# A change to a kernel

A Trainium2 kernel in Tile. Each change is traced through the code before it is run; then its result is given, and at the end why.

## The inputs

From the reference program:

~~~python
D_MODEL = 1024
BATCH = 1
SEQ = 1024
DEPTH = 1
SSM_D_INNER = D_MODEL
SSM_HEAD_DIM = 64
SSM_HEADS = SSM_D_INNER // SSM_HEAD_DIM
SSM_GROUPS = 4
SSM_STATE = 128
SSM_CONV = 4
SSM_CHUNK = 128
SSM_CONV_DIM = SSM_D_INNER + 2 * SSM_GROUPS * SSM_STATE
ATT_D = D_MODEL
ATT_HEAD_DIM = 64
ATT_HEADS = ATT_D // ATT_HEAD_DIM
ATT_BLOCK = 128
RMS_EPS = 1e-6
IN_SPLITS = (SSM_D_INNER, SSM_CONV_DIM, SSM_HEADS, ATT_D, ATT_D, ATT_D, ATT_HEADS, ATT_D, D_MODEL, D_MODEL)
IN_COLS = SSM_D_INNER + SSM_CONV_DIM + SSM_HEADS + 4 * ATT_D + ATT_HEADS + 2 * D_MODEL
kernel_name = 'hybrid_ssd_fox_gated_merge'
_drawn_inputs = setup_inputs
def setup_inputs(seed: int = 0) -> dict:
    key = jax.random.key(seed)
    ks = jax.random.split(key, 16)
    f32 = jnp.float32
    nl = DEPTH
    nrm = jax.random.normal
    x = nrm(ks[0], (BATCH, SEQ, D_MODEL), f32)
    pre_norm_g = 1.0 + 0.05 * nrm(ks[1], (nl, D_MODEL), f32)
    w_in = nrm(ks[2], (nl, D_MODEL, IN_COLS), f32) * D_MODEL ** -0.5
    conv_w = nrm(ks[3], (nl, SSM_CONV, SSM_CONV_DIM), f32) * SSM_CONV ** -0.5
    conv_b = 0.02 * nrm(ks[4], (nl, SSM_CONV_DIM), f32)
    dt0 = jnp.exp(jax.random.uniform(ks[5], (nl, SSM_HEADS), f32, minval=math.log(1e-3), maxval=math.log(1e-1)))
    dt_bias = dt0 + jnp.log(-jnp.expm1(-dt0))
    a_log = jnp.log(jax.random.uniform(ks[6], (nl, SSM_HEADS), f32, minval=1.0, maxval=16.0))
    d_skip = 1.0 + 0.1 * nrm(ks[7], (nl, SSM_HEADS), f32)
    ssm_norm_g = 1.0 + 0.05 * nrm(ks[8], (nl, SSM_D_INNER), f32)
    fgate_b = jax.random.uniform(ks[9], (nl, ATT_HEADS), f32, minval=1.0, maxval=4.0)
    w_branch_ssm = nrm(ks[10], (nl, SSM_D_INNER, D_MODEL), f32) * SSM_D_INNER ** -0.5
    w_branch_att = nrm(ks[11], (nl, ATT_D, D_MODEL), f32) * ATT_D ** -0.5
    w_out = nrm(ks[12], (nl, D_MODEL, D_MODEL), f32) * D_MODEL ** -0.5
    post_norm_g = 1.0 + 0.05 * nrm(ks[13], (nl, D_MODEL), f32)
    return {'x': x, 'pre_norm_g': pre_norm_g, 'w_in': w_in, 'conv_w': conv_w, 'conv_b': conv_b,
            'dt_bias': dt_bias, 'a_log': a_log, 'd_skip': d_skip, 'ssm_norm_g': ssm_norm_g,
            'fgate_b': fgate_b, 'w_branch_ssm': w_branch_ssm, 'w_branch_att': w_branch_att,
            'w_out': w_out, 'post_norm_g': post_norm_g}
def setup_inputs(seed=0):
    import zlib
    import numpy as np
    out = dict(_drawn_inputs(seed))
    spreads = {}
    factors = {'conv_b': 2.977}
    for name, (base, spread) in spreads.items():
        noise = np.random.default_rng([zlib.crc32(name.encode()), seed]).standard_normal(out[name].shape)
        drawn = base * np.exp(spread * noise) if base else spread * noise
        out[name] = __import__('jax').numpy.asarray(drawn.astype(out[name].dtype))
    for name, factor in factors.items():
        out[name] = (out[name] * factor).astype(out[name].dtype)
    return out
~~~

## The kernel

This version passes the check below. Parts that the changes do not touch are left out, as marked.

~~~python
import itertools
from contextlib import ExitStack
import concourse.bass as bass
from concourse import mybir
from concourse._compat import with_exitstack
from concourse.masks import make_identity
F32 = mybir.dt.float32
F32R = mybir.dt.float32r
BF16 = mybir.dt.bfloat16
AF = mybir.ActivationFunctionType
ALU = mybir.AluOpType
AX = mybir.AxisListType
PSUM = bass.MemoryType.PSUM
P = 128
T = 1024
D = 1024
NK = D // P
KH = NK // 2
NT = T // P
HALF = 512
NG = 4
HEADS = 16
EPS = 1e-6
NEG = -1.0e30
# ... lines 25 to 44 left out
def _interleave(main, main_cost, fill, fill_cost):
    done = [0.0, 0.0]
    gens = [main, fill]
    cost = [main_cost, max(fill_cost, 1e-9)]
    live = [True, True]
    while any(live):
        w = 0 if done[0] / cost[0] <= done[1] / cost[1] else 1
        if not live[w]:
            w = 1 - w
        try:
            done[w] += next(gens[w])
        except StopIteration:
            live[w] = False
            done[w] = 1e9
def _chain(*gens):
    for g in gens:
        yield from g
def _run(gen):
    for _ in gen:
        pass
def half(ch):
    return slice(ch * HALF, (ch + 1) * HALF)
@with_exitstack
def hybrid_layer(ctx: ExitStack, tc, a, out):
    nc = tc.nc
    const = ctx.enter_context(tc.tile_pool(name="const", bufs=1))
    gp = ctx.enter_context(tc.tile_pool(name="gp", bufs=4))
    ident = const.tile([P, P], F32, name="ident")
    make_identity(nc, ident)
    onesr = const.tile([P, P], F32R, name="onesr")
    ones = onesr.bitcast(F32)
    nc.vector.memset(ones, 1.0)
    tri = const.tile([P, P], F32, name="tri")
    nc.gpsimd.affine_select(tri, ones, [[1, P]], ALU.is_ge, 0.0, base=0, channel_multiplier=-1)
    stri = const.tile([P, P], F32, name="stri")
# ... lines 80 to 84 left out
    preg = cst[:, 80:88]
    ng = cst[:, 88:96]
    dsk = cst[:, 96:104]
    alog = cst[:, 104:120]
    bdf = cst[0:32, 120:121]
    epst = const.tile([P, 1], F32, name="epst")
    nc.vector.memset(epst, EPS)
    warm = const.tile([P, 1], F32, name="warm")
    nc.scalar.activation(warm, epst, AF.Sqrt)
# ... lines 94 to 100 stand in the diff
    gs_dram = tc.dram_tile([NK, P, T], F32, name="gs_dram")
    ga_dram = tc.dram_tile([NK, P, T], F32, name="ga_dram")
    qh_dram = tc.dram_tile([NK, P, T], F32, name="qh_dram")
    ql_dram = tc.dram_tile([NK, P, T], F32, name="ql_dram")
    kh_dram = tc.dram_tile([NK, P, T], F32, name="kh_dram")
    kl_dram = tc.dram_tile([NK, P, T], F32, name="kl_dram")
    v_dram = tc.dram_tile([NK, P, NT, P], F32, name="v_dram")
    ys_dram = tc.dram_tile([NK, P, T], F32, name="ys_dram")
    ya_dram = tc.dram_tile([NK, P, T], F32, name="ya_dram")
# ... lines 110 to 120 stand in the diff
    xp = phase_a.enter_context(tc.tile_pool(name="xp", bufs=1))
    XOPS = ("b11", "b21", "-b22", "t1", "-t2", "t3", "t4")
    xop = {
        n: tuple(xp.tile([P, KH, HALF], F32R, name=f"x{i}{part}") for part in "hl") for i, n in enumerate(XOPS)
    }
    def column_halves(key):
        if key[0] == "v":
            quad, j = divmod(key[1], 2)
            return [a["wv"][quad, h][:, :, j * P : (j + 1) * P] for h in range(2)]
        u = a["wu"][_UNIT[key]]
        return [u[:, 0:KH, :], u[:, KH:NK, :]]
    class Pair:
# ... lines 133 to 135 left out
        def load(self, names):
            for n in names:
                t = wp.tile([P, KH, P], F32, tag="raw", bufs=6, name="raw")
                nc.sync.dma_start(t, column_halves(self.keys[int(n[1]) - 1])[int(n[2]) - 1])
                self.raw[n] = t
# ... lines 141 to 146 left out
            t = wp.tile([P, KH, P], F32, tag="sum", bufs=2, name="sum")
# ... lines 148 to 181 left out
        def give(self, unit, ch, ps, s=None, how=None):
# ... lines 183 to 242 left out
        def through(self, pair):
            last = max(n for n, (p, _) in enumerate(self.steps) if p is pair)
            while self.at <= last:
                self.step()
                yield 2.75
    def tanh_gate(dram, i):
        t = {}
        def dst(ch):
            t[ch] = small()
            return t[ch]
        def post(ch):
            nc.scalar.activation(t[ch], t[ch], AF.Tanh, scale=0.5)
            nc.sync.dma_start(dram[i, :, half(ch)], t[ch])
        return dst, post
    def silu_gate(dram, i):
        t = {}
        def dst(ch):
            t[ch] = small()
            return t[ch]
        def post(ch):
            th = small()
            nc.scalar.activation(th, t[ch], AF.Tanh, scale=0.5)
            nc.vector.scalar_tensor_tensor(th, th, 1.0, t[ch], ALU.add, ALU.mult)
            nc.sync.dma_start(dram[i, :, half(ch)], th)
        return dst, post
    def parts(hdram, ldram, i, scale):
        t = {}
        def dst(ch):
            t[ch] = small()
            return t[ch]
        def post(ch):
            hi = small()
            nc.scalar.activation(hi.bitcast(F32R), t[ch], AF.Copy, scale=scale)
            nc.vector.scalar_tensor_tensor(t[ch].bitcast(F32R), t[ch], scale, hi, ALU.mult, ALU.subtract)
# ... lines 277 to 290 stand in the diff
        df = [prop.tile([32, HALF], F32, name=f"df{n}") for n in range(2)]
        def tiles_of(hf):
            tiles = []
            for j in range(4):
                t = hf * 4 + j
                xt = pro.tile([P, D], F32, tag="xt", bufs=4, name="xt")
                nc.sync.dma_start(xt, a["x"][t * P : (t + 1) * P, :])
                sqt = pro.tile([P, D], BF16, tag="sqt", bufs=1, name="sqt")
                nc.scalar.activation(sqt, xt, AF.Square, accum_out=ss[:, t : t + 1])
                nc.scalar.activation(rstd[:, t : t + 1], ss[:, t : t + 1], AF.Sqrt, bias=epst, scale=1.0 / D)
# ... lines 301 to 304 left out
        def turned(tiles, k):
            pt = prop.tile([P, HALF], F32, tag="pt", bufs=2, name="pt")
# ... lines 307 to 309 left out
        def put(name, j, src, sign=1.0):
# ... lines 311 to 316 left out
        tiles = tiles_of(0)
# ... lines 318 to 322 left out
        tiles = tiles_of(1)
        for j in range(KH):
            hi2 = []
            for k in (j, j + KH):
                pt = turned(tiles, k)
# ... lines 328 to 332 left out
            t1 = small()
            nc.vector.tensor_tensor(t1, b12, b11, ALU.subtract)
            put("t1", j, t1)
            t2 = small()
            nc.vector.tensor_tensor(t2, b22, t1, ALU.subtract)
            put("-t2", j, t2, -1.0)
            t3 = small()
            nc.vector.tensor_tensor(t3, b22, b12, ALU.subtract)
            put("t3", j, t3)
# ... lines 342 to 430 stand in the diff
                if "u" not in st:
                    st["u"] = sp.tile([P, T + 4], F32, tag="u", bufs=2, name="u")
                    nc.vector.memset(st["u"][:, 0:3], 0.0)
                return st["u"][:, 3 + ch * HALF : 3 + (ch + 1) * HALF]
            def chunk(ch):
                if name not in groups[g]:
                    tag = name[0:2] if name[0] == "x" else name
                    groups[g][name] = sp.tile([P, T], F32, tag=tag, bufs=2 if name[0] == "x" else 1, name=name)
                d = groups[g][name][:, half(ch)]
                u, o = st["u"], ch * HALF
                nc.scalar.activation(
                    d, u[:, o + 3 : o + 3 + HALF], AF.Identity, scale=cw[:, tile_idx, 3:4],
                    bias=cb[:, tile_idx : tile_idx + 1],
# ... lines 444 to 464 left out
                tr = pp.tile([P, HALF], F32, tag="tr", bufs=2, name="tr_v")
# ... lines 466 to 471 left out
        def ssd(g):
            xs, bt, ct = [groups[g][f"xs{j}"] for j in range(2)], groups[g]["bt"], groups[g]["ct"]
# ... lines 474 to 476 left out
            for c in range(NT):
                cs = slice(c * P, (c + 1) * P)
                csb = sp.tile([P, 4, P], F32, tag="csb", bufs=2, name="csb")
                nc.sync.dma_start(csb, cs_dram[hs, cs].unsqueeze(0).to_broadcast([P, 4, P]))
                tr = pp.tile([P, HALF], F32, tag="tr", bufs=2, name="tr")
                nc.tensor.transpose(tr[:, 0:P], xs[0][:, cs], ident)
                nc.tensor.transpose(tr[:, P : 2 * P], xs[1][:, cs], ident)
                xdt = sp.tile([P, 4, 64], F32, tag="xdt", bufs=2, name="xdt")
                nc.vector.tensor_tensor(
                    xdt, tr[:, 0 : 2 * P].rearrange("p (h d) -> p h d", h=4),
                    dtn[:, c, hs].unsqueeze(2).to_broadcast([P, 4, 64]), ALU.mult,
                )
                nc.tensor.matmul(tr[:, 3 * P :], bt[:, cs], ct[:, cs], start=True, stop=True)
                cbm = sp.tile([P, P], F32, tag="cbm", bufs=2, name="cbm")
# ... lines 491 to 501 stand in the diff
                    nc.scalar.activation(ce, csb, AF.Exp)
                    nc.gpsimd.tensor_tensor(ce, ce, ct[:, cs].unsqueeze(1).to_broadcast([P, 4, P]), ALU.mult)
                if c < NT - 1:
                    nc.tensor.transpose(tr[:, 2 * P : 3 * P], bt[:, cs], ident)
                    bn = sp.tile([P, P], F32, tag="bn", bufs=2, name="bn")
                    nc.scalar.activation(bn, tr[:, 2 * P : 3 * P], AF.Copy)
                    xe = sp.tile([P, 4, 64], F32, tag="xe", bufs=1, name="xe")
                    nc.gpsimd.tensor_tensor(
                        xe, xdt, tend[:, c, hs].unsqueeze(2).to_broadcast([P, 4, 64]), ALU.mult
                    )
                    st = pp.tile([P, 4, 64], F32, tag="st", bufs=1, name="st")
# ... lines 513 to 546 left out
        def gate_and_norm(g):
            xs = [groups[g][f"xs{j}"] for j in range(2)]
            for ch in range(2):
                sl = half(ch)
                sq = []
                for j in range(2):
                    z = small()
                    nc.sync.dma_start(z, zg_dram[2 * g + j, :, sl])
                    nc.vector.tensor_tensor(xs[j][:, sl], xs[j][:, sl], z, ALU.mult)
                    nc.scalar.activation(z, xs[j][:, sl], AF.Square)
                    sq.append(z)
                nc.vector.tensor_tensor(sq[0], sq[0], sq[1], ALU.add)
# ... lines 559 to 577 stand in the diff
        for g in range(NG):
            inputs.append((
                Pair((("b", g), ("c", g)), (conv(g, "bt", 8 + g), conv(g, "ct", 12 + g))),
                Pair(
                    (("x", 2 * g), ("x", 2 * g + 1)),
                    tuple(conv(g, f"xs{j}", 2 * g + j) for j in range(2)),
                ),
# ... lines 585 to 779 stand in the diff
            def evac(ch, sl, ps, i=i):
                msr = small("msr")
                nc.sync.dma_start(msr, ms_dram[i, :, sl])
                m = small("m")
                nc.sync.dma_start(m, ga_dram[i, :, sl])
                nc.vector.scalar_tensor_tensor(m, m, 1.0, ps, ALU.add, ALU.mult)
                nc.vector.tensor_tensor(m, m, msr, ALU.add)
# ... lines 787 to 794 stand in the diff
        wol = fp.tile([P, NK - 3, D], F32R, name="wol")
        for k in range(3, NK):
            raw = wq.tile([P, D], F32, tag="raw", name="raw")
            nc.sync.dma_start(raw, a["wo"][k * P : (k + 1) * P, :])
            nc.scalar.activation(woh[:, k - 3, :], raw, AF.Copy)
            nc.vector.tensor_tensor(wol[:, k - 3, :], raw, woh[:, k - 3, :], ALU.subtract)
            wo.append((woh[:, k - 3, :], wol[:, k - 3, :]))
        postg = fp.tile([P, D], F32, name="postg")
        nc.gpsimd.dma_start(postg, a["postg"])
        def out_mm(po, t, k, chs=(0, 1)):
            tsl = slice(t * P, (t + 1) * P)
            wh, wl = wo[k]
            for ch in chs:
                sl = half(ch)
# ... lines 809 to 816 left out
            sq = fp.tile([P, HALF], F32, tag="sq", bufs=2, name="sq")
# ... lines 818 to 885 left out
~~~

## The check

Each version is built for the chip and then run in the instruction-level simulator with its race detector on. The run must end, and the outputs must be finite and agree with the reference within bounds. A version can fail by a data race, a semaphore race, a deadlock, NaN or inf, wrong values, a read of memory that it has not written, or a refusal by the build. The simulator fills memory that was never written with NaN and refuses most reads of bytes that still belong to an earlier tile. Tile gives a tile its slot at its first write; tiles of one tag take their slots in the order in which the code first writes them, while other ready work may be reordered; a deadlock over slots is found when the kernel is built.

## Change 1, to the kernel above

~~~diff
--- before.py
+++ after.py
@@ -94,7 +94,10 @@
     eps4 = const.tile([P, 1], F32, name="eps4")
     nc.vector.memset(eps4, 4.0 * EPS)
     nc.vector.tensor_scalar(cst[:, 0:80], cst[:, 0:80], 0.5, None, ALU.mult)
-    f_dram = tc.dram_tile([HEADS, 2, T], F32, name="f_dram")
+    f_dram = tc.dram_tile([HEADS, T], F32, name="f_dram")
+    st_dram = tc.dram_tile([NK, 4, T], F32, name="st_dram")
+    r_dram = tc.dram_tile([NG, T], F32, name="r_dram")
+    rr_dram = tc.dram_tile([NG, T], F32, name="rr_dram")
     cs_dram = tc.dram_tile([HEADS, T], F32, name="cs_dram")
     zg_dram = tc.dram_tile([NK, P, T], F32, name="zg_dram")
     za_dram = tc.dram_tile([NK, P, T], F32, name="za_dram")
@@ -110,11 +113,7 @@
     ms_dram = tc.dram_tile([NK, P, T], F32, name="ms_dram")
     def small(name="th"):
         return gp.tile([P, HALF], F32, tag="th", name=name)
-    dtn = const.tile([P, NT, 32], F32, name="dtn")
-    da = const.tile([P, NT, HEADS], F32, name="da")
-    tend = const.tile([P, NT, HEADS], F32, name="tend")
-    cdec = const.tile([P, NT, HEADS], F32, name="cdec")
-    cscol = const.tile([P, NT, HEADS], F32, name="cscol")
+    nfcol = const.tile([P, NT, HEADS], F32, name="nfcol")
     phase_a = ExitStack()
     wp = phase_a.enter_context(tc.tile_pool(name="wp", bufs=1))
     pj = phase_a.enter_context(tc.tile_pool(name="pj", bufs=1, space=PSUM))
@@ -277,14 +276,11 @@
             nc.sync.dma_start(hdram[i, :, half(ch)], hi)
             nc.sync.dma_start(ldram[i, :, half(ch)], t[ch])
         return dst, post
-    df_scope = ExitStack()
-    dfp = df_scope.enter_context(tc.tile_pool(name="dfp", bufs=1, reuse_waits="tile"))
-    wdf = dfp.tile([P, NK, 32], F32, name="wdf")
-    nc.sync.dma_start(wdf, a["wdf"])
-    dft = dfp.tile([32, T], F32, name="dft")
-    with tc.tile_pool(name="pro", bufs=1, reuse_waits="tile") as pro, tc.tile_pool(
-        name="prop", bufs=1, space=PSUM, reuse_waits="tile"
+    with tc.tile_pool(name="pro", bufs=1, reuse_waits="tile", side="right") as pro, tc.tile_pool(
+        name="prop", bufs=1, space=PSUM, reuse_waits="tile", side="right"
     ) as prop:
+        wdf = pro.tile([P, NK, 32], F32, name="wdf")
+        nc.scalar.dma_start(wdf, a["wdf"])
         ss = pro.tile([P, NT], F32, name="ss")
         rstd = pro.tile([P, NT], F32, name="rstd")
         low = pro.tile([P, NK, HALF], F32, name="low")
@@ -342,89 +338,100 @@
             nc.vector.tensor_tensor(t2, t2, b21, ALU.subtract)
             put("t4", j, t2)
             put("-b22", j, b22, -1.0)
+        dft = [small("dft") for n in range(2)]
         for n in range(2):
-            nc.scalar.activation(dft[:, half(n)], df[n], AF.Identity, bias=bdf)
-    def dt_and_f(pool, pp):
-        fc = pool.tile([HEADS, T], F32, name="fc")
-        fr = pool.tile([HEADS, 2, T], F32, name="fr")
-        csr = pool.tile([HEADS, T], F32, name="csr")
-        u = pool.tile([P, NT, 32], F32, name="u")
-        zz = pool.tile([P, NT, 32], F32, name="zz")
-        z2 = pool.tile([P, NT, 32], F32, name="z2")
-        w_ea = pool.tile([P, 256 + HEADS], F32, name="w_ea")
-        w = w_ea[:, 0:256].rearrange("p (c h) -> p c h", c=NT)
-        ea = w_ea[:, 256:]
-        nc.vector.tensor_scalar(ea, alog, -1.0, None, ALU.mult)
-        pt = pp.tile([P, HALF], F32, tag="tr", bufs=2, name="pt_df")
-        for c in range(NT):
-            nc.tensor.transpose(pt[:, c * 32 : (c + 1) * 32], dft[:, c * P : (c + 1) * P], ident[0:32, 0:32])
-        nc.vector.tensor_copy(u, pt[:, 0 : NT * 32].rearrange("p (c h) -> p c h", c=NT))
-        nc.vector.scalar_tensor_tensor(w, u, -1.0, u, ALU.mult, ALU.max)
-        nc.scalar.activation(w_ea, w_ea, AF.Exp, scale=-1.0)
-        nc.vector.tensor_scalar(zz, w, 2.0, None, ALU.add)
-        nc.vector.reciprocal(zz, zz)
-        nc.vector.tensor_tensor(zz, zz, w, ALU.mult)
-        nc.vector.tensor_tensor(z2, zz, zz, ALU.mult)
-        nc.vector.tensor_scalar(w, z2, 1.0 / 17.0, 1.0 / 15.0, ALU.mult, ALU.add)
-        for n in (13, 11, 9, 7, 5, 3, 1):
-            nc.vector.tensor_tensor(w, w, z2, ALU.mult)
-            nc.vector.tensor_scalar(w, w, 1.0 / n, None, ALU.add)
-        nc.vector.tensor_tensor(w, w, zz, ALU.mult)
-        nc.vector.tensor_scalar(z2[:, :, 0:16], u[:, :, 0:16], 0.0, None, ALU.max)
-        nc.vector.tensor_scalar(z2[:, :, 16:32], u[:, :, 16:32], 0.0, None, ALU.min)
-        nc.vector.scalar_tensor_tensor(
-            dtn[:, :, 0:16], w[:, :, 0:16], 2.0, z2[:, :, 0:16], ALU.mult, ALU.add
-        )
-        nc.vector.scalar_tensor_tensor(
-            dtn[:, :, 16:32], w[:, :, 16:32], -2.0, z2[:, :, 16:32], ALU.mult, ALU.add
-        )
-        nc.vector.scalar_tensor_tensor(
-            da, dtn[:, :, 0:16], -1.0, ea.unsqueeze(1).to_broadcast([P, NT, HEADS]), ALU.mult, ALU.mult
-        )
-        daf = da.rearrange("p c h -> p (c h)")
-        pe_ = pp.tile([P, HALF], F32, tag="tr", bufs=2, name="pt_te")
-        nc.tensor.matmul(pe_[:, 0:P], stri, daf, start=True, stop=True)
-        nc.tensor.matmul(pe_[:, P : 2 * P], ones, daf, start=True, stop=True)
-        nc.tensor.matmul(pe_[:, 2 * P : 3 * P], tri, daf, start=True, stop=True)
-        nc.scalar.activation(tend, pe_[:, 0:P].rearrange("p (c h) -> p c h", c=NT), AF.Exp)
-        nc.scalar.activation(cdec, pe_[:, P : 2 * P].rearrange("p (c h) -> p c h", c=NT), AF.Exp)
-        nc.scalar.activation(cscol, pe_[:, 2 * P : 3 * P].rearrange("p (c h) -> p c h", c=NT), AF.Copy)
-        for ch in range(2):
-            pc = pp.tile([P, HALF], F32, tag="tr", bufs=2, name="pt_cs")
-            for j in range(4):
-                nc.tensor.matmul(pc[0:HEADS, j * P : (j + 1) * P], da[:, ch * 4 + j, :], tri, start=True, stop=True)
-            nc.scalar.activation(csr[:, half(ch)], pc[0:HEADS, :], AF.Copy)
-        nc.sync.dma_start(cs_dram, csr)
-        for ch in range(2):
-            pf = pp.tile([P, HALF], F32, tag="tr", bufs=2, name="pt_f")
-            for j in range(4):
-                c = ch * 4 + j
-                nc.tensor.matmul(
-                    pf[0:HEADS, j * P : (j + 1) * P], dtn[:, c, 16:32], tri, start=True, stop=True
+            nc.scalar.activation(dft[n][0:32, :], df[n], AF.Identity, bias=bdf)
+    with tc.tile_pool(name="ssm", bufs=1, reuse_waits="tile", side="right") as sp, tc.tile_pool(
+        name="ssmp", bufs=1, space=PSUM, reuse_waits="tile", side="right"
+    ) as pp:
+        dtn = sp.tile([P, NT, 32], F32, name="dtn")
+        da = sp.tile([P, NT, HEADS], F32, name="da")
+        tend = sp.tile([P, NT, HEADS], F32, name="tend")
+        cdec = sp.tile([P, NT, HEADS], F32, name="cdec")
+        cscol = sp.tile([P, NT, HEADS], F32, name="cscol")
+        groups = [{} for _ in range(NG)]
+        def dt_and_f(pool):
+            fc = pool.tile([P, T], F32, tag="xs", bufs=2, name="fc")[0:HEADS, :]
+            csr = pool.tile([P, T], F32, tag="xs", bufs=2, name="csr")[0:HEADS, :]
+            pair = [
+                pool.tile([P, 4, P], F32, tag="csb", bufs=2, name="t").rearrange("p a b -> p (a b)") for _ in range(2)
+            ]
+            u, zz, z2, w = (
+                pair[n][:, o : o + 256].rearrange("p (c h) -> p c h", c=NT) for n in range(2) for o in (0, 256)
+            )
+            ea = pool.tile([P, HEADS], F32, name="ea")
+            nc.scalar.activation(ea, alog, AF.Exp)
+            pt = pp.tile([P, HALF], F32, tag="tr", bufs=2, name="pt_df")
+            for c in range(NT):
+                nc.tensor.transpose(
+                    pt[:, c * 32 : (c + 1) * 32], dft[c // 4][0:32, (c % 4) * P : (c % 4 + 1) * P], ident[0:32, 0:32]
                 )
-            for j in range(4):
-                c = ch * 4 + j
-                if c == 0:
-                    nc.vector.tensor_copy(fc[:, 0:P], pf[0:HEADS, 0:P])
-                else:
-                    nc.vector.tensor_scalar(
-                        fc[:, c * P : (c + 1) * P], pf[0:HEADS, j * P : (j + 1) * P],
-                        fc[:, c * P - 1 : c * P], None, ALU.add,
+            nc.vector.tensor_copy(u, pt[:, 0 : NT * 32].rearrange("p (c h) -> p c h", c=NT))
+            nc.vector.scalar_tensor_tensor(w, u, -1.0, u, ALU.mult, ALU.max)
+            nc.scalar.activation(w, w, AF.Exp, scale=-1.0)
+            nc.vector.tensor_scalar(zz, w, 2.0, None, ALU.add)
+            nc.vector.reciprocal(zz, zz)
+            nc.vector.tensor_tensor(zz, zz, w, ALU.mult)
+            nc.vector.tensor_tensor(z2, zz, zz, ALU.mult)
+            yield 3.0
+            nc.vector.tensor_scalar(w, z2, 1.0 / 17.0, 1.0 / 15.0, ALU.mult, ALU.add)
+            for n in (13, 11, 9, 7, 5, 3, 1):
+                nc.vector.tensor_tensor(w, w, z2, ALU.mult)
+                nc.vector.tensor_scalar(w, w, 1.0 / n, None, ALU.add)
+            nc.vector.tensor_tensor(w, w, zz, ALU.mult)
+            yield 3.0
+            nc.vector.tensor_scalar(z2[:, :, 0:16], u[:, :, 0:16], 0.0, None, ALU.max)
+            nc.vector.tensor_scalar(z2[:, :, 16:32], u[:, :, 16:32], 0.0, None, ALU.min)
+            nc.vector.scalar_tensor_tensor(
+                dtn[:, :, 0:16], w[:, :, 0:16], 2.0, z2[:, :, 0:16], ALU.mult, ALU.add
+            )
+            nc.vector.scalar_tensor_tensor(
+                dtn[:, :, 16:32], w[:, :, 16:32], -2.0, z2[:, :, 16:32], ALU.mult, ALU.add
+            )
+            nc.vector.scalar_tensor_tensor(
+                da, dtn[:, :, 0:16], -1.0, ea.unsqueeze(1).to_broadcast([P, NT, HEADS]), ALU.mult, ALU.mult
+            )
+            yield 3.0
+            daf = da.rearrange("p c h -> p (c h)")
+            pe_ = pp.tile([P, HALF], F32, tag="tr", bufs=2, name="pt_te")
+            nc.tensor.matmul(pe_[:, 0:P], stri, daf, start=True, stop=True)
+            nc.tensor.matmul(pe_[:, P : 2 * P], ones, daf, start=True, stop=True)
+            nc.tensor.matmul(pe_[:, 2 * P : 3 * P], tri, daf, start=True, stop=True)
+            nc.scalar.activation(tend, pe_[:, 0:P].rearrange("p (c h) -> p c h", c=NT), AF.Exp)
+            nc.scalar.activation(cdec, pe_[:, P : 2 * P].rearrange("p (c h) -> p c h", c=NT), AF.Exp)
+            nc.scalar.activation(cscol, pe_[:, 2 * P : 3 * P].rearrange("p (c h) -> p c h", c=NT), AF.Copy)
+            for ch in range(2):
+                pc = pp.tile([P, HALF], F32, tag="tr", bufs=2, name="pt_cs")
+                for j in range(4):
+                    nc.tensor.matmul(pc[0:HEADS, j * P : (j + 1) * P], da[:, ch * 4 + j, :], tri, start=True, stop=True)
+                nc.scalar.activation(csr[:, half(ch)], pc[0:HEADS, :], AF.Copy)
+                yield 3.0
+            nc.sync.dma_start(cs_dram, csr)
+            for ch in range(2):
+                pf = pp.tile([P, HALF], F32, tag="tr", bufs=2, name="pt_f")
+                for j in range(4):
+                    c = ch * 4 + j
+                    nc.tensor.matmul(
+                        pf[0:HEADS, j * P : (j + 1) * P], dtn[:, c, 16:32], tri, start=True, stop=True
                     )
-        nc.vector.tensor_scalar(fr[:, 0, :].bitcast(F32R), fc, -1.0, None, ALU.mult)
-        nc.vector.scalar_tensor_tensor(
-            fr[:, 1, :].bitcast(F32R), fc, -1.0, fr[:, 0, :], ALU.mult, ALU.subtract
-        )
-        nc.sync.dma_start(f_dram, fr)
-    with tc.tile_pool(name="dtp", bufs=1, reuse_waits="tile") as dtp, tc.tile_pool(
-        name="dtpp", bufs=1, space=PSUM, reuse_waits="tile"
-    ) as dtpp:
-        dt_and_f(dtp, dtpp)
-    df_scope.close()
-    with tc.tile_pool(name="ssm", bufs=1, reuse_waits="tile") as sp, tc.tile_pool(
-        name="ssmp", bufs=1, space=PSUM, reuse_waits="tile"
-    ) as pp:
-        groups = [{} for _ in range(NG)]
+                for j in range(4):
+                    c = ch * 4 + j
+                    if c == 0:
+                        nc.vector.tensor_scalar(fc[:, 0:P], pf[0:HEADS, 0:P], -1.0, None, ALU.mult)
+                    else:
+                        nc.vector.tensor_scalar(
+                            fc[:, c * P : (c + 1) * P], pf[0:HEADS, j * P : (j + 1) * P],
+                            -1.0, fc[:, c * P - 1 : c * P], ALU.mult, ALU.add,
+                        )
+                yield 3.0
+            nc.sync.dma_start(f_dram, fc)
+            pt = pp.tile([P, HALF], F32, tag="tr", bufs=2, name="pt_nf")
+            for c in range(NT):
+                nc.tensor.transpose(
+                    pt[:, c * HEADS : (c + 1) * HEADS], fc[:, c * P : (c + 1) * P], ident[0:HEADS, 0:HEADS]
+                )
+            nc.scalar.activation(nfcol, pt[:, 0 : NT * HEADS].rearrange("p (c h) -> p c h", c=NT), AF.Copy)
+            yield 1.0
         def conv(g, name, tile_idx):
             st = {"have": set()}
             def dst(ch):
@@ -491,11 +498,10 @@
                 nc.vector.tensor_tensor(cbm, tr[:, 3 * P :], tri, ALU.mult)
                 m4 = sp.tile([P, 4, P], F32, tag="m4", bufs=2, name="m4")
                 for h in range(4):
-                    nc.vector.tensor_scalar(
-                        m4[:, h, :], csb[:, h, :], cscol[:, c, 4 * g + h : 4 * g + h + 1], 0.0,
-                        ALU.subtract, ALU.min,
+                    nc.scalar.activation(
+                        m4[:, h, :], csb[:, h, :], AF.Relu, scale=-1.0, bias=cscol[:, c, 4 * g + h : 4 * g + h + 1]
                     )
-                nc.scalar.activation(m4, m4, AF.Exp)
+                nc.scalar.activation(m4, m4, AF.Exp, scale=-1.0)
                 nc.vector.tensor_tensor(m4, m4, cbm.unsqueeze(1).to_broadcast([P, 4, P]), ALU.mult)
                 if c > 0:
                     ce = sp.tile([P, 4, P], F32, tag="ce", bufs=1, name="ce")
@@ -559,19 +565,31 @@
                 sqp = wp.tile([P, 2, KH, P], F32R, tag="wop", bufs=4, name="sqp").rearrange("p a b c -> p a (b c)")
                 nc.scalar.activation(sqp[:, 0, :], sq[0], AF.Copy)
                 nc.vector.tensor_tensor(sqp[:, 1, :], sq[0], sqp[:, 0, :], ALU.subtract)
+                yield 2.0
                 pv = pp.tile([P, HALF], F32, tag="tr", bufs=2, name="pv")
                 for j in range(2):
                     nc.tensor.matmul(pv, onesr, sqp[:, j, :], start=(j == 0), stop=(j == 1))
-                r = sq[1]
-                nc.scalar.activation(r, pv, AF.Sqrt, bias=eps4, scale=1.0 / 256.0)
-                nc.vector.reciprocal(r, r)
+                row = sq[1][0:1, :]
+                nc.scalar.activation(row, pv[0:1, :], AF.Identity, bias=eps4[0:1, :], scale=1.0 / 256.0)
+                nc.sync.dma_start(r_dram[g : g + 1, sl], row)
+            rc = sp.tile([P, NT], F32, tag="rc", bufs=1, name="rc")
+            nc.sync.dma_start(rc, r_dram[g].rearrange("(b p) -> p b", p=P))
+            yield 2.0
+            nc.scalar.activation(rc, rc, AF.Sqrt)
+            nc.vector.reciprocal(rc, rc)
+            nc.sync.dma_start(rr_dram[g].rearrange("(b p) -> p b", p=P), rc)
+            yield 2.0
+            for ch in range(2):
+                sl = half(ch)
+                r = small()
+                nc.sync.dma_start(r, rr_dram[g : g + 1, sl].to_broadcast([P, HALF]))
                 for j in range(2):
                     i = 2 * g + j
-                    y = sq[0] if j else small()
                     nc.vector.scalar_tensor_tensor(
-                        y, xs[j][:, sl], ng[:, i : i + 1], r, ALU.mult, ALU.mult
+                        xs[j][:, sl], xs[j][:, sl], ng[:, i : i + 1], r, ALU.mult, ALU.mult
                     )
-                    nc.sync.dma_start(ys_dram[i, :, sl], y)
+                    nc.sync.dma_start(ys_dram[i, :, sl], xs[j][:, sl])
+                yield 1.0
         def both(kind, i, handler):
             return Pair(((kind, 2 * i), (kind, 2 * i + 1)), (handler(2 * i), handler(2 * i + 1)))
         inputs, fills = [], []
@@ -585,195 +603,175 @@
             ))
             fills.append([
                 both("z", g, lambda i: silu_gate(zg_dram, i)),
-                both("gs", g, lambda i: tanh_gate(gs_dram, i)),
-                both("v", g, values),
                 both("q", g, lambda i: parts(qh_dram, ql_dram, i, 0.125)),
                 both("k", g, lambda i: parts(kh_dram, kl_dram, i, 1.0)),
-                both("ga", g, lambda i: tanh_gate(ga_dram, i)),
-                both("za", g, lambda i: silu_gate(za_dram, i)),
+                both("v", g, values),
             ])
-        stream = Stream([p for g in range(NG) for p in (*inputs[g], *fills[g])])
+        late = [both("za", g, lambda i: silu_gate(za_dram, i)) for g in range(4)]
+        late += [both("gs", g, lambda i: tanh_gate(gs_dram, i)) for g in range(4)]
+        late += [both("ga", g, lambda i: tanh_gate(ga_dram, i)) for g in range(4)]
+        stream = Stream([p for g in range(NG) for p in (*inputs[g], *fills[g])] + late)
+        _run(stream.through(inputs[0][0]))
+        norm = dt_and_f(sp)
         for g in range(NG):
-            _run(stream.through(inputs[g][1]))
-            _run(stream.through(fills[g][0]))
-            rest = 7 * (len(fills[g]) - (2 if g == NG - 1 else 1))
-            _interleave(ssd(g), 24.0, stream.through(fills[g][-2 if g == NG - 1 else -1]), 2.75 * rest)
-            gate_and_norm(g)
-        _run(stream.through(fills[-1][-1]))
-    phase_a.close()
-    wq = ctx.enter_context(tc.tile_pool(name="wq", bufs=2))
-    pmm = ctx.enter_context(tc.tile_pool(name="pmm", bufs=2, space=PSUM))
-    def load_split(src, shape):
-        raw = wq.tile(shape, F32, tag="raw", name="raw")
-        nc.sync.dma_start(raw, src)
-        wh = wq.tile(shape, F32R, tag="wh", bufs=3, name="wh")
-        nc.scalar.activation(wh, raw, AF.Copy)
-        wl = wq.tile(shape, F32R, tag="wl", bufs=3, name="wl")
-        nc.vector.tensor_tensor(wl, raw, wh, ALU.subtract)
-        return wh, wl
-    def product(src, xh, xl, evac):
-        wh, wl = load_split(src, [P, NK, P])
-        for ch in range(2):
-            sl = half(ch)
-            ps = pmm.tile([P, HALF], F32, tag="mm", name="ps_in")
-            for k in range(NK):
-                nc.tensor.matmul(ps, wh[:, k, :], xh[k][:, sl], start=(k == 0), stop=False)
-                nc.tensor.matmul(ps, wh[:, k, :], xl[k][:, sl], start=False, stop=False)
-                nc.tensor.matmul(ps, wl[:, k, :], xh[k][:, sl], start=False, stop=(k == NK - 1))
-            evac(ch, sl, ps)
-            yield 5.2
-    def split_rows(pool, dram, name):
-        yh = [pool.tile([P, T], F32R, name=f"{name}h{i}") for i in range(NK)]
-        yl = [pool.tile([P, T], F32R, name=f"{name}l{i}") for i in range(NK)]
-        for i in range(NK):
-            raw = wq.tile([P, T], F32, tag="raw", name="raw_y")
-            nc.sync.dma_start(raw, dram[i])
-            nc.scalar.activation(yh[i], raw, AF.Copy)
-            nc.vector.tensor_tensor(yl[i], raw, yh[i], ALU.subtract)
-        return yh, yl
-    brs = ExitStack()
-    bs = brs.enter_context(tc.tile_pool(name="brs", bufs=1, reuse_waits="tile", side="right"))
-    ysh, ysl = split_rows(bs, ys_dram, "ys")
-    def ssm_product(i):
-        def evac(ch, sl, ps):
-            g = small()
-            nc.sync.dma_start(g, gs_dram[i, :, sl])
-            nc.vector.scalar_tensor_tensor(g, g, 1.0, ps, ALU.add, ALU.mult)
-            nc.sync.dma_start(ms_dram[i, :, sl], g)
-        return product(a["wbs"][i], ysh, ysl, evac)
-    with tc.tile_pool(name="att", bufs=1, reuse_waits="tile") as ap, tc.tile_pool(
-        name="attp", bufs=1, space=PSUM, reuse_waits="tile"
+            _interleave(norm, 10.0, stream.through(fills[g][0]), 2 * 19.25)
+            _interleave(ssd(g), 24.0, stream.through(fills[g][3]), 3 * 19.25)
+            norm = gate_and_norm(g)
+        _interleave(norm, 10.0, stream.through(late[0]), 19.25)
+    with tc.tile_pool(name="att", bufs=1, reuse_waits="tile", side="right") as ap, tc.tile_pool(
+        name="attp", bufs=1, space=PSUM, reuse_waits="tile", side="right"
     ) as pp:
-        sets = []
-        for ch, n in ((0, 0), (0, 1), (1, 0)):
-            s = {
-                name: [ap.tile([P, HALF], F32R, name=f"{name}{e}_{ch}{n}") for e in range(2)]
-                for name in ("qa", "ka", "qb", "kb")
-            }
-            nc.vector.memset(s["qb"][1][0:64, :].bitcast(F32), 0.0)
-            nc.gpsimd.memset(s["kb"][1][0:64, :].bitcast(F32), 0.0)
-            nc.vector.memset(s["qb"][0][64:66, :].bitcast(F32), 1.0)
-            nc.vector.memset(s["qb"][1][0:2, :].bitcast(F32), 1.0)
-            sets.append(s)
-        identb = ap.tile([P, P], BF16, name="identb")
-        nc.vector.tensor_copy(identb, ident)
-        maskb = ap.tile([P, P], BF16, name="maskb")
-        mtmp = small("mtmp")
-        nc.vector.tensor_scalar(mtmp[:, 0:P], stri, 0.0, None, ALU.mult)
-        nc.gpsimd.affine_select(
-            mtmp[:, 0:P], mtmp[:, 0:P], [[-1, P]], ALU.is_ge, NEG, base=0, channel_multiplier=1
-        )
-        nc.vector.tensor_copy(maskb, mtmp[:, 0:P])
-        def operands(hp, ch):
-            return sets[hp % 2] if ch == 0 else sets[2]
-        def load(hp, ch):
-            s = operands(hp, ch)
-            sl = half(ch)
+        nmr = ap.tile([P, T], F32R, name="nmr")
+        nc.vector.memset(nmr.bitcast(F32), 0.0)
+        def att_heads(hp):
+            qk = {}
+            for n, dram in (("qh", qh_dram), ("kh", kh_dram), ("ql", ql_dram), ("kl", kl_dram)):
+                qk[n] = ap.tile([P, T], F32R, tag=n, name=n)
+                nc.sync.dma_start(qk[n].bitcast(F32), dram[hp])
+            fb = []
             for e in range(2):
-                r = slice(64 * e, 64 * e + 64)
-                o = slice(64 * (1 - e), 64 * (1 - e) + 64)
-                r0 = 64 * (1 - e)
-                nc.sync.dma_start(s["ka"][e][r, :].bitcast(F32), kh_dram[hp, r, sl])
-                nc.sync.dma_start(s["ka"][e][o, :].bitcast(F32), kh_dram[hp, r, sl])
-                nc.sync.dma_start(s["kb"][e][r, :].bitcast(F32), kl_dram[hp, r, sl])
-                nc.sync.dma_start(s["kb"][e][r0 : r0 + 2, :].bitcast(F32), f_dram[2 * hp + e, :, sl])
-                nc.sync.dma_start(s["qa"][e][r, :].bitcast(F32), qh_dram[hp, r, sl])
-                nc.sync.dma_start(s["qa"][e][o, :].bitcast(F32), ql_dram[hp, r, sl])
-                nc.sync.dma_start(s["qb"][e][r, :].bitcast(F32), qh_dram[hp, r, sl])
-        vs = {}
-        def load_v(hp):
-            vs[hp] = ap.tile([P, NT, P], F32, tag="v", bufs=2, name="v")
-            nc.sync.dma_start(vs[hp], v_dram[hp])
-        def att_heads(hp):
-            v = vs.pop(hp)
-            av = None
+                fb.append(ap.tile([P, T], F32, tag="w", bufs=2, name="fb"))
+                nc.sync.dma_start(fb[e], f_dram[2 * hp + e : 2 * hp + e + 1, :].to_broadcast([P, T]))
+            stat = ap.tile([P, 2, 2, NT], F32R, tag="stat", bufs=2, name="stat")
+            statf = stat.bitcast(F32)
+            rows = [slice(64 * e, 64 * e + 64) for e in range(2)]
             for i in range(NT - 1, -1, -1):
-                isl = slice(i % 4 * P, (i % 4 + 1) * P)
-                q = operands(hp, i // 4)
+                isl = slice(i * P, (i + 1) * P)
                 n = (i + 1) * P
-                spans = [(0, n)] if n <= HALF else [(0, HALF), (HALF, n)]
-                pts = []
+                mx = ap.tile([P, 2], F32, tag="mx", bufs=4, name="mx")
+                sf = [ap.tile([P, T], F32, tag="p", bufs=4, name="sf") for e in range(2)]
                 for e in range(2):
-                    kk = slice(0, 66) if e == 0 else slice(0, 128)
-                    nm = ap.tile([P, 3], F32, tag="nm", bufs=4, name="nm")
-                    sm = ap.tile([P, 2], F32, tag="sm", bufs=4, name="sm")
-                    ss_ = []
-                    for j, (c0, c1) in enumerate(spans):
-                        s = pp.tile([P, HALF], F32, tag="s", bufs=3, name="s")
-                        ss_.append(s)
-                        w = c1 - c0
-                        last = c1 == n
-                        k = operands(hp, j)
-                        nc.tensor.matmul(s[:, 0:w], q["qa"][e][:, isl], k["ka"][e][:, 0:w], start=True, stop=False)
+                    nc.gpsimd.affine_select(
+                        fb[e][:, isl], fb[e][:, isl], [[-1, P]], ALU.is_ge, NEG, base=0, channel_multiplier=1
+                    )
+                for c0 in range(0, n, HALF):
+                    c1 = min(c0 + HALF, n)
+                    w = c1 - c0
+                    s = [pp.tile([P, HALF], F32, tag="s", bufs=3, name="s") for e in range(2)]
+                    for m, (x, y) in enumerate((("qh", "kh"), ("qh", "kl"), ("ql", "kh"))):
+                        for e in range(2):
+                            nc.tensor.matmul(
+                                s[e][:, 0:w], qk[x][rows[e], isl], qk[y][rows[e], c0:c1],
+                                start=(m == 0), stop=(m == 2),
+                            )
+                    for e in range(2):
+                        nc.vector.tensor_tensor_reduce(
+                            sf[e][:, c0:c1], s[e][:, 0:w], fb[e][:, c0:c1], 1.0,
+                            -3.0e38 if c0 == 0 else mx[:, e : e + 1], ALU.add, ALU.max, mx[:, e : e + 1],
+                        )
+                nc.vector.tensor_scalar(stat[:, 0, :, i], mx, -1.0, None, ALU.mult)
+                sm = ap.tile([P, 2], F32, tag="sm", bufs=4, name="sm")
+                for e in range(2):
+                    nc.scalar.activation(
+                        sf[e][:, 0:n], sf[e][:, 0:n], AF.Exp, bias=statf[:, 0, e, i : i + 1],
+                        accum_out=sm[:, e : e + 1],
+                    )
+                nc.vector.tensor_scalar(sm, sm, 2.0, None, ALU.mult)
+                nc.vector.reciprocal(statf[:, 1, :, i], sm)
+                yield 0.3 + 0.18 * (i + 1)
+            tp = pp.tile([P, HALF], F32, tag="s", bufs=3, name="tp")
+            nc.tensor.transpose(tp[0:32, 0:P], statf.rearrange("p a e i -> p (a e i)"), ident)
+            st = ap.tile([32, P], F32, tag="st", bufs=2, name="st")
+            nc.scalar.activation(st, tp[0:32, 0:P], AF.Copy)
+            nc.sync.dma_start(st_dram[hp].rearrange("a (i p) -> (a i) p", p=P), st)
+            for e in range(2):
+                nc.sync.dma_start(nmr[64 * e : 64 * e + 1, :].bitcast(F32), st_dram[hp, e : e + 1, :])
+            v = ap.tile([P, NT, P], F32, tag="w", bufs=2, name="v")
+            nc.sync.dma_start(v, v_dram[hp])
+            rb = ap.tile([P, T], F32, tag="w", bufs=2, name="rb")
+            for e in range(2):
+                nc.sync.dma_start(rb[rows[e], :], st_dram[hp, 2 + e : 3 + e, :].to_broadcast([64, T]))
+            yield 7.0
+            for h in range(2):
+                av = pp.tile([P, HALF], F32, tag="av", bufs=1, name="av")
+                last = 4 * h + 3
+                for b in range(last + 1):
+                    bsl = slice(b * P, (b + 1) * P)
+                    q0 = max(b * P, h * HALF)
+                    q1 = (h + 1) * HALF
+                    w = q1 - q0
+                    s = [pp.tile([P, HALF], F32, tag="s", bufs=3, name="sT") for e in range(2)]
+                    for m, (x, y) in enumerate((("kh", "qh"), ("kl", "qh"), ("kh", "ql"))):
+                        for e in range(2):
+                            nc.tensor.matmul(
+                                s[e][:, 0:w], qk[x][rows[e], bsl], qk[y][rows[e], q0:q1], start=(m == 0), stop=False
+                            )
+                    for e in range(2):
+                        nc.tensor.matmul(s[e][:, 0:w], onesr[rows[e], :], nmr[rows[e], q0:q1], start=False, stop=True)
+                    pt = ap.tile([P, T], F32, tag="p", bufs=4, name="pt").rearrange("p (e q) -> p e q", e=2)
+                    for e in range(2):
+                        nc.scalar.activation(
+                            pt[:, e, 0:w], s[e][:, 0:w], AF.Exp, bias=nfcol[:, b, 2 * hp + e : 2 * hp + e + 1]
+                        )
+                    if b >= 4 * h:
+                        nc.gpsimd.affine_select(
+                            pt[:, :, 0:P], pt[:, :, 0:P], [[0, 2], [1, P]], ALU.is_ge, 0.0, base=0,
+                            channel_multiplier=-1,
+                        )
+                    for e in range(2):
                         nc.tensor.matmul(
-                            s[:, 0:w], q["qb"][e][kk, isl], k["kb"][e][kk, 0:w], start=False, stop=not last
+                            av[rows[e], q0 - h * HALF : HALF], v[:, b, rows[e]], pt[:, e, 0:w],
+                            start=(b == 0), stop=(b == last), skip_group_check=True,
                         )
-                        if last:
-                            nc.tensor.matmul(s[:, w - P : w], identb, maskb, start=False, stop=True)
-                        nc.vector.tensor_reduce(nm[:, j : j + 1], s[:, 0:w], AX.X, ALU.max, negate=True)
-                    if len(spans) == 2:
-                        nc.vector.tensor_tensor(nm[:, 2:3], nm[:, 0:1], nm[:, 1:2], ALU.min)
-                    bias = nm[:, 2:3] if len(spans) == 2 else nm[:, 0:1]
-                    p = ap.tile([P, NT, P], F32, tag="p", bufs=3, name="p")
-                    pf = p.rearrange("p b q -> p (b q)")[:, 0:n]
-                    for j, (c0, c1) in enumerate(spans):
-                        nc.scalar.activation(
-                            pf[:, c0:c1], ss_[j][:, 0 : c1 - c0], AF.Exp, bias=bias, accum_out=sm[:, j : j + 1]
-                        )
-                    if len(spans) == 2:
-                        nc.vector.tensor_tensor(sm[:, 0:1], sm[:, 0:1], sm[:, 1:2], ALU.add)
-                    sm = sm[:, 0:1]
-                    nc.vector.reciprocal(sm, sm)
-                    nc.gpsimd.tensor_scalar(pf, pf, sm, 0.5, ALU.mult, ALU.mult)
-                    hp_pts = []
-                    for b0 in range(0, i + 1, 4):
-                        nb = min(4, i + 1 - b0)
-                        tp = pp.tile([P, 4, P], F32, tag="t", bufs=2, name="tp")
-                        for b in range(nb):
-                            nc.tensor.transpose(tp[:, b, :], p[:, b0 + b, :], ident)
-                        pt = ap.tile([P, 4, P], F32, tag="pt", bufs=6, name="pt")
-                        if (e + b0 // 4) % 2 == 0:
-                            nc.vector.tensor_copy(pt[:, 0:nb, :], tp[:, 0:nb, :])
-                        else:
-                            nc.scalar.activation(pt[:, 0:nb, :], tp[:, 0:nb, :], AF.Copy)
-                        hp_pts.append(pt)
-                    pts.append(hp_pts)
-                if i % 4 == 3:
-                    av = pp.tile([P, HALF], F32, tag="av", bufs=1, name="av")
-                asl = slice((i % 4) * P, (i % 4 + 1) * P)
-                for b in range(i + 1):
-                    for e in range(2):
-                        h0 = e * 64
-                        nc.tensor.matmul(
-                            av[e * 64 : e * 64 + 64, asl], v[:, b, h0 : h0 + 64], pts[e][b // 4][:, b % 4, :],
-                            start=(b == 0), stop=(b == i),
-                        )
-                if i % 4 == 0:
-                    sl = half(i // 4)
-                    z = small()
-                    nc.sync.dma_start(z, za_dram[hp, :, sl])
-                    nc.vector.tensor_tensor(z, av, z, ALU.mult)
-                    nc.sync.dma_start(ya_dram[hp, :, sl], z)
-                yield 0.6 * (i + 1)
-        load_v(0)
-        load(0, 1)
-        load(0, 0)
-        for hp in range(NK):
-            if hp < NK - 1:
-                load_v(hp + 1)
-                load(hp + 1, 0)
-            heads = att_heads(hp)
-            fill = ssm_product(hp) if hp < 6 else iter(())
-            _interleave(itertools.islice(heads, 4), 15.6, itertools.islice(fill, 1), 5.2)
-            if hp < NK - 1:
-                load(hp + 1, 1)
-            _interleave(heads, 6.0, fill, 5.2)
-    _run(ssm_product(6))
-    with tc.tile_pool(name="brb", bufs=1, reuse_waits="tile") as bp:
-        yh, yl = split_rows(bp, ya_dram, "ya")
-        _run(ssm_product(7))
+                    yield 0.2 + 1.8 * w / HALF
+                sl = half(h)
+                z = small()
+                nc.sync.dma_start(z, za_dram[hp, :, sl])
+                nc.gpsimd.tensor_tensor(z, z, rb[:, sl], ALU.mult)
+                nc.vector.tensor_tensor(z, av, z, ALU.mult)
+                nc.sync.dma_start(ya_dram[hp, :, sl], z)
+        _interleave(_chain(*(att_heads(hp) for hp in range(NK - 1))), 7 * 38.0, stream.through(late[-1]), 11 * 19.25)
+        phase_a.close()
+        wq = ctx.enter_context(tc.tile_pool(name="wq", bufs=2))
+        pmm = ctx.enter_context(tc.tile_pool(name="pmm", bufs=2, space=PSUM))
+        def load_split(src, shape):
+            raw = wq.tile(shape, F32, tag="raw", name="raw")
+            nc.sync.dma_start(raw, src)
+            wh = wq.tile(shape, F32R, tag="wh", bufs=3, name="wh")
+            nc.scalar.activation(wh, raw, AF.Copy)
+            wl = wq.tile(shape, F32R, tag="wl", bufs=3, name="wl")
+            nc.vector.tensor_tensor(wl, raw, wh, ALU.subtract)
+            return wh, wl
+        def product(src, xh, xl, evac):
+            wh, wl = load_split(src, [P, NK, P])
+            for ch in range(2):
+                sl = half(ch)
+                ps = pmm.tile([P, HALF], F32, tag="mm", name="ps_in")
+                for k in range(NK):
+                    nc.tensor.matmul(ps, wh[:, k, :], xh[k][:, sl], start=(k == 0), stop=False)
+                    nc.tensor.matmul(ps, wh[:, k, :], xl[k][:, sl], start=False, stop=False)
+                    nc.tensor.matmul(ps, wl[:, k, :], xh[k][:, sl], start=False, stop=(k == NK - 1))
+                evac(ch, sl, ps)
+                yield 5.2
+        def split_rows(pool, dram, name):
+            yh = [pool.tile([P, T], F32R, name=f"{name}h{i}") for i in range(NK)]
+            yl = [pool.tile([P, T], F32R, name=f"{name}l{i}") for i in range(NK)]
+            def go():
+                for i in range(NK):
+                    raw = wq.tile([P, T], F32, tag="raw", name="raw_y")
+                    nc.sync.dma_start(raw, dram[i])
+                    nc.scalar.activation(yh[i], raw, AF.Copy)
+                    nc.vector.tensor_tensor(yl[i], raw, yh[i], ALU.subtract)
+                    yield 1.2
+            return yh, yl, go()
+        brs = ExitStack()
+        bs = brs.enter_context(tc.tile_pool(name="brs", bufs=1, reuse_waits="tile"))
+        ysh, ysl, go = split_rows(bs, ys_dram, "ys")
+        def ssm_product(i):
+            def evac(ch, sl, ps):
+                g = small()
+                nc.sync.dma_start(g, gs_dram[i, :, sl])
+                nc.vector.scalar_tensor_tensor(g, g, 1.0, ps, ALU.add, ALU.mult)
+                nc.sync.dma_start(ms_dram[i, :, sl], g)
+            return product(a["wbs"][i], ysh, ysl, evac)
+        _interleave(att_heads(NK - 1), 30.0, _chain(go, ssm_product(0)), 30.0)
+    for i in range(1, 6):
+        _run(ssm_product(i))
+    with tc.tile_pool(name="brb", bufs=1, reuse_waits="tile", side="right") as bp:
+        yh, yl, go = split_rows(bp, ya_dram, "ya")
+        _interleave(_chain(*(ssm_product(i) for i in (6, 7))), 21.0, go, 10.0)
         brs.close()
-        big = ctx.enter_context(tc.tile_pool(name="big", bufs=1, reuse_waits="tile", side="right"))
+        big = ctx.enter_context(tc.tile_pool(name="big", bufs=1, reuse_waits="tile"))
         mh = big.tile([P, NK, T], F32R, name="mh")
         ml = big.tile([P, NK, T], F32R, name="ml")
         for i in range(NK):
@@ -787,8 +785,8 @@
                 nc.scalar.activation(mh[:, i, sl], m, AF.Copy)
                 nc.vector.tensor_tensor(ml[:, i, sl], m, mh[:, i, sl], ALU.subtract)
             _run(product(a["wba"][i], yh, yl, evac))
-    with tc.tile_pool(name="fin", bufs=1, reuse_waits="tile") as fp, tc.tile_pool(
-        name="finp", bufs=6, space=PSUM, reuse_waits="tile"
+    with tc.tile_pool(name="fin", bufs=1, reuse_waits="tile", side="right") as fp, tc.tile_pool(
+        name="finp", bufs=6, space=PSUM, reuse_waits="tile", side="right"
     ) as pp:
         wo = [load_split(a["wo"][k * P : (k + 1) * P, :], [P, D]) for k in range(3)]
         woh = fp.tile([P, NK - 3, D], F32R, name="woh")
~~~

### Trace

1. The hunks in order.
 - Scratch: `f_dram` becomes [16, 1024]; `st_dram`, `r_dram`, `rr_dram` are new.
 - Constants: `dtn`, `da`, `tend`, `cdec`, `cscol` leave `const`; `nfcol` joins it.
 - Prologue: `wdf` moves into `pro` and loads on the ACT queue; `pro` and `prop` get `side="right"`.
 - `dft` becomes two `small` tiles of tag "th" (4 slots).
 - `dt_and_f` becomes a generator inside `ssm`; `fc` and `csr` take tag "xs" (2 slots), and u, zz, z2, w take two "csb" tiles (2 slots).
 - `ssd`: the decay uses Relu and a negated Exp.
 - `gate_and_norm`: becomes a generator, with the reciprocal root through `r_dram` and `rr_dram`, and `xs` scaled in place.
 - Schedule: new pair order, and `norm` interleaved with the stream.
 - Attention: a statistics pass, then transposed scores. The tail pools swap sides.

2. Is the new `ssd` decay the same function? Relu with scale -1 and bias `cscol` gives max(cscol - csb, 0). Exp with scale -1 gives exp(min(csb - cscol, 0)), which is what the removed lines computed. Closed by algebra.

3. Does `fc` hold the right sign? The first block is -pf. A later block is pf * -1 plus `fc[:, c * P - 1 : c * P]`, already the negative running sum. So `f_dram` and `nfcol` hold -F, added per key both in the max pass (`fb`) and in the Exp bias. `ea` was exp(-(-alog)) and is now exp(alog). Both agree.

4. Do the workspaces in "csb" outlive their slots? u and zz sit in tile 0 at columns 0 and 256, z2 and w in tile 1. Two tiles in two slots; their last readers are the `ALU.min` line for u and the `dtn` lines for z2 and w, before any `csb` load of `ssd(0)`. `dft` takes two of four "th" slots and is read by the transposes in the first part of the generator. The first pair run is b/c, whose visible destinations are `u`, not `small`. No cycle here.

5. Tag "xs" has two slots and now four claimants at the start: `fc`, `csr`, and group 0's `xs0`, `xs1`, because `conv` sets `tag = name[0:2] if name[0] == "x" else name` with `bufs=2` in the same pool `sp`. Which of them are first written first? A slot is given at the first write, so the early `pool.tile(...)` lines for `fc` and `csr` reserve nothing. The emission order decides.

6. Run the emission by hand. `_run(stream.through(inputs[0][0]))` emits the b/c pair. Then comes `_interleave(norm, 10.0, stream.through(fills[0][0]), 38.5)`. `through` walks every step up to the last step of the z pair, and the x pair comes before it in the stream. A pair is budgeted 19.25, at 2.75 per step, so seven steps: x ends with step 7, z with step 14.
 - Trip 1: both at 0, norm goes: the transposes, u, w, zz, z2; yields 3, ratio 0.30.
 - Stream steps 1 to 5: 13.75 / 38.5 = 0.357.
 - Norm: the series; 0.60.
 - Stream steps 6 to 9: 24.75 / 38.5 = 0.643. The x pair is through.
 - Norm: `dtn`, `da`; 0.90.
 - Stream steps 10 to 13: 35.75 / 38.5 = 0.929.
 - Norm: `pe_`, `tend`, `cdec`, `cscol`, then `pc` and the first write of `csr`: `nc.scalar.activation(csr[:, half(ch)], pc[0:HEADS, :], AF.Copy)`; 1.20.
 - Stream step 14, then it stops; norm runs its remainder, with `fc` written last.
 So `csr` is first written after thirteen steps, six steps past the end of the x pair.

7. Are the conv outputs written by then? The bodies of `step` and `give` are left out. `chunk` creates the tile and writes it with `nc.scalar.activation(d, u[...], AF.Identity, ...)`. A pair finished by `through` has to have delivered, since `ssd` reads `xs[0][:, cs]` with no other call between, and a six-step lag would exceed most of another pair's work. The reading is therefore that `xs0` and `xs1` of group 0 are first written before `csr`, and hold both "xs" slots.

8. When are those slots free? `xs0` and `xs1` are read by the transposes in `ssd(0)`, then read and written in `gate_and_norm(0)`, ending with `nc.sync.dma_start(ys_dram[i, :, sl], xs[j][:, sl])`. Their release needs `ssd(0)` and the norm to finish. `csr` must wait for it.

9. Does `ssd(0)` need `csr`? Its first load is `nc.sync.dma_start(csb, cs_dram[hs, cs]...)`, and `cs_dram` is written only by `nc.sync.dma_start(cs_dram, csr)`. So `csr` waits on `xs0`/`xs1`, these wait on `ssd(0)` and `gate_and_norm(0)`, and `ssd(0)` waits on `cs_dram` from `csr`. Other ready work may move, but no reordering breaks this, as every edge is a data or slot edge. `fc` needs a slot as well, and `pt_cs` and `pt_f` would hold the "tr" banks meanwhile. In the old version `dt_and_f` ran wholly in its own pool before `ssm` opened, so the tag was not shared.

10. The later groups, for comparison: xs of g+1 waits on gate of g, which needs only `r_dram`, `rr_dram` and "th" tiles, none made from xs of g+1. That ordering closes; only the first round cycles.

11. Attention, briefly. `fb[e][:, isl]` is masked at i and later trips use columns below i * P, so no mask leaks. The two `s` tiles of a pair are separate PSUM tiles, so row tiles at rows 0 and 64 do not write one bank at the same time, which the Trainium skill rules out on its PSUM page. The `av` group starts at b = 0 with all 512 columns, and e = 0 and e = 1 write different quadrants, so neither `first_mm` clears the other's bits. `nmr` is zero except rows 0 and 64, loaded from `st_dram` after its store. `stat` is completely written before the transpose.

12. Weighing: values in the new arithmetic check out wherever they are printed. The certain fault is the slot cycle on "xs", independent of timing, and found when the kernel is built, before any run. One hidden element is the exact step in which `chunk` fires, with about six steps of margin. Forecast: a deadlock over slots.

Verdict before the run: it deadlocks (chance of passing: 6 in 100).

### Result

The version deadlocked.

~~~text
DeadlockException: Deadlock detected!
Tile u_2043 (needed by I-2044, InstMemset from kernel.py::440) is waiting for a slot of tag 'u' (without tag= or offset=, a tile's tag is its name) of pool 'ssm' (bufs=2); all of that tag's slots are held by u_1852, u_1934.
Tile csr_626 (needed by I-979, InstActivation from kernel.py::407) is waiting for a slot of tag 'xs' of pool 'ssm' (bufs=2); all of that tag's slots are held by xs0_672, xs1_792.
Tile pt_f_1008 (needed by I-1009, InstMatmult from kernel.py::414) is waiting for a slot of tag 'tr' of pool 'ssmp' (bufs=2); all of that tag's slots are held by pt_cs_1001, pt_cs_974.
Tile raw_1918 (needed by I-1919, InstDMACopy from kernel.py::138) is waiting for a slot of tag 'raw' (without tag= or offset=, a tile's tag is its name) of pool 'wp' (bufs=6); all of that tag's slots are held by raw_1587, raw_1687, raw_1689, raw_1835, raw_1837, raw_1916.
Tile bt_1855 (needed by I-1856, InstActivation from kernel.py::448) is waiting for a slot of tag 'bt' (without tag= or offset=, a tile's tag is its name) of pool 'ssm' (bufs=1); all of that tag's slots are held by bt_483.
Tile pc_1883 (needed by I-1884, InstMatmult from kernel.py::173) is waiting for a slot of tag 'c' of pool 'pj' (bufs=1); all of that tag's slots are held by pc_1671.
Tile sum_1955 (needed by I-1956, InstTensorTensor from kernel.py::147) is waiting for a slot of tag 'sum' (without tag= or offset=, a tile's tag is its name) of pool 'wp' (bufs=2); all of that tag's slots are held by sum_1765, sum_1830.
If the tiles on a line above must be live at the same time, raise bufs= for their tag or give some of them another tag.
  line 880, in kernel: with tile.TileContext(nc, schedule_with_timeline_sim=True) as tc:
~~~

## Trying a fix

Steps 5 to 9 found this cycle. `csr_626`, first written by I-979 at line 407, needs an "xs" slot of 'ssm' while `xs0_672` and `xs1_792` hold both. They wait for `ssd(0)`, whose `cs_dram` comes from `csr`. `bt_483` is likewise held for `ssd(0)`.

~~~diff
--- before.py
+++ after.py
@@ -612,6 +612,6 @@
         late += [both("ga", g, lambda i: tanh_gate(ga_dram, i)) for g in range(4)]
         stream = Stream([p for g in range(NG) for p in (*inputs[g], *fills[g])] + late)
-        _run(stream.through(inputs[0][0]))
-        norm = dt_and_f(sp)
+        _interleave(dt_and_f(sp), 22.0, stream.through(inputs[0][0]), 19.25)
+        norm = iter(())
         for g in range(NG):
             _interleave(norm, 10.0, stream.through(fills[g][0]), 2 * 19.25)
~~~

`dt_and_f` now ends inside the b/c pair, so `csr` and `fc` take the two "xs" slots first. Both are freed by their own stores and transposes, none of which needs `xs0` or `xs1`. The pool sizes stay as they were. The remaining risk is a fault that the deadlock hid: "th" slots shared by `gate_and_norm(3)` and the `za` pair, or something in the new attention. The slot cycle itself is closed, so a pass is more likely than not. Chance of passing: 77 in 100.

The patched version deadlocked.

~~~text
DeadlockException: Deadlock detected!
Tile m4_2572 (needed by I-2573, InstActivation from kernel.py::501) is waiting for a slot of tag 'm4' (without tag= or offset=, a tile's tag is its name) of pool 'ssm' (bufs=2); all of that tag's slots are held by m4_2366, m4_2459.
Tile ce_2579 (needed by I-2580, InstActivation from kernel.py::508) is waiting for a slot of tag 'ce' (without tag= or offset=, a tile's tag is its name) of pool 'ssm' (bufs=1); all of that tag's slots are held by ce_2466.
Tile csb_2753 (needed by I-2754, InstDMACopy from kernel.py::487) is waiting for a slot of tag 'csb' (without tag= or offset=, a tile's tag is its name) of pool 'ssm' (bufs=2); all of that tag's slots are held by csb_2562, csb_2652.
[cut]
~~~

### A second try, on top of the first

The first cycle is gone, and a second one that it hid now shows. The message is cut. `ce_2466` is likely the `ce` of c = 1, which would make `m4_2366` and `m4_2459` chunks 0 and 1, in `ssd(1)` by their numbers. They are likely held because `xs` of group 1 never comes. In the loop, norm pieces 1 to 4 are emitted by stream step 9, and the two pieces with `r = small()` after steps 12 and 13. The x pair delivers in steps 8 to 14. Its conv likely takes a "th" tile first written from `xs` of group 1, hence ahead of an `r`. That `xs` waits for group 0's slots, which need `r`, and "th" keeps code order. Step 10 missed this. A repair must emit all of `norm` before the x pair; `norm` therefore pairs with b/c in every group.

~~~diff
--- before.py
+++ after.py
@@ -612,8 +612,8 @@
         late += [both("ga", g, lambda i: tanh_gate(ga_dram, i)) for g in range(4)]
         stream = Stream([p for g in range(NG) for p in (*inputs[g], *fills[g])] + late)
-        _interleave(dt_and_f(sp), 22.0, stream.through(inputs[0][0]), 19.25)
-        norm = iter(())
+        norm = dt_and_f(sp)
         for g in range(NG):
-            _interleave(norm, 10.0, stream.through(fills[g][0]), 2 * 19.25)
+            _interleave(norm, 10.0, stream.through(inputs[g][0]), 19.25)
+            _run(stream.through(fills[g][0]))
             _interleave(ssd(g), 24.0, stream.through(fills[g][3]), 3 * 19.25)
             norm = gate_and_norm(g)
~~~

Each `norm` is fully emitted before the x pair writes a new `xs`, so both `r` tiles precede any "th" tile made from it. Group 0 keeps the order of the first repair, with `csr` and `fc` ahead of `xs0`. The `bt` and `ct` slots wait only for `ssd` of the previous group. No tile is added. Still open are "th" sharing between `gate_and_norm(3)` and the `za` pair, and the new attention. Chance of passing: 73 in 100.

The patched version passed the check.

The pass bears out the two orders together: `dt_and_f` and the gates of groups 0 to 2 are now emitted in full before the next x pair, while `gate_and_norm(3)` has no x pair after it. The patch removes the wait in the order of the code; `norm` is still interleaved with b/c, but no longer with x and z. The second cycle is inferred: the printed part of its message names neither "th" nor "xs", and that conv takes "th" from `xs` is a guess at left-out lines. "A repair must emit all of `norm`" is too strict: by that reading it is enough that both `r` tiles are first written ahead of those temporaries, or have another tag. Neither variant was run.

## Why change 1 failed

A slot is given at the first write, first writes of one tag keep code order, and a slot is freed after its tile's last use. A tile therefore must not stand behind tiles that fill the slots of its tag and whose release needs its own result, as `csr` stood behind `xs0` and `xs1`. Before the change `dt_and_f` ran to its end in pools of its own, and `gate_and_norm(g)` was a plain call with no stream step inside it.

The run after the first repair showed another deadlock, most likely a cycle over two tags. Where a tile's first write reads another that still waits for a slot, every later tile of its tag waits too. If one of those later tiles is needed to free that slot, nothing moves. By the inferred reading the later tiles are the `r` tiles of "th", the slot is one of "xs", and the tile ahead of them is a conv temporary. With `norm` emitted in full before the x pair, every `r` comes before any temporary made from the next `xs`.

On a chip. The build stops while the instructions are being ordered, so no program exists and nothing reaches a chip.

The trace in hindsight. Steps 5 to 9 decided the first fault. Step 6's ratios recount correctly: 13.75 / 38.5 = 0.357, 24.75 / 38.5 = 0.643, 35.75 / 38.5 = 0.929. Its seven steps per pair are inferred from the cost constants, and steps 6 and 7 rested on left-out bodies; the first message settles that both xs tiles came before `csr`. Step 4's finding on "csb" stands: the "csb" wait after the first try is at line 487, the load in `ssd`.

One detail of step 9 is false: `pt_f` holds no "tr" bank, since the message shows it waiting while two pt_cs tiles hold both. Step 10 is wrong where it says "That ordering closes; only the first round cycles". It listed the tiles that the gate needs and left out the order of their first writes against the conv work interleaved with them; its list also omits `zg_dram`, `sqp` of tag "wop", `pv` and `rc`. The run after the first repair deadlocked again, and emitting the gate ahead of the x pair ended it.

The algebra of steps 2 and 3 and the attention lines of step 11 stand unchanged in the patched version, which passed.

To carry over. When a block run to completion becomes a generator interleaved with other work and shares a tag with it, list the first writes on each shared tag in emission order. For every round, check that no earlier tile's first write needs the later tile's result, directly or through a slot of another tag. Where the earlier tiles fill the tag's slots, check the same for the last use that has to free one.
